# A change to a kernel

A Trainium2 kernel in raw Bass. Each change is traced through the code before it is run; then its result is given, and at the end why.

## The inputs

From the reference program:

~~~python
D_MODEL = 1024
BATCH = 1
SEQ = 2048
DEPTH = 1
CHUNK = 64
N_META = 16
D_MIX = 2 * D_MODEL
SB_WIDTH = D_MIX // 2
SB_HEAD_DIM = 64
SB_HEADS = SB_WIDTH // SB_HEAD_DIM
SB_QBLOCK = 128
SSD_WIDTH = D_MIX - SB_WIDTH
SSD_HEAD_DIM = 64
SSD_HEADS = SSD_WIDTH // SSD_HEAD_DIM
SSD_GROUPS = 2
SSD_HEADS_PER_GROUP = SSD_HEADS // SSD_GROUPS
SSD_STATE = 128
SSD_CONV = 4
SSD_XBC = SSD_WIDTH + 2 * SSD_GROUPS * SSD_STATE
IN_WIDTHS = (SB_WIDTH, SB_WIDTH, SB_WIDTH, SB_WIDTH, SSD_WIDTH, SSD_XBC, SSD_HEADS)
D_IN = sum(IN_WIDTHS)
EPS = 1e-5
DT_MIN = 1e-3
DT_MAX = 1e-1
kernel_name = "hybrid_stickbreak_ssd_block"
_drawn_inputs = setup_inputs
def setup_inputs(seed: int = 0) -> dict:
    key = jax.random.key(seed)
    ks = jax.random.split(key, 13)
    nrm = jax.random.normal
    x = nrm(ks[0], (BATCH, SEQ, D_MODEL), jnp.float32)
    meta_tokens = nrm(ks[1], (N_META, D_MODEL), jnp.float32)
    norm_w = 1.0 + 0.02 * nrm(ks[2], (DEPTH, D_MODEL), jnp.float32)
    w_in = nrm(ks[3], (DEPTH, D_MODEL, D_IN), jnp.float32) * D_MODEL ** -0.5
    conv_w = nrm(ks[4], (DEPTH, SSD_CONV, SSD_XBC), jnp.float32) * SSD_CONV ** -0.5
    conv_b = 0.02 * nrm(ks[5], (DEPTH, SSD_XBC), jnp.float32)
    dt0 = jnp.exp(jax.random.uniform(ks[6], (DEPTH, SSD_HEADS), jnp.float32,
                                     minval=math.log(DT_MIN), maxval=math.log(DT_MAX)))
    dt_bias = dt0 + jnp.log(-jnp.expm1(-dt0))
    a_log = jnp.log(jax.random.uniform(ks[7], (DEPTH, SSD_HEADS), jnp.float32, minval=1.0, maxval=16.0))
    d_skip = 1.0 + 0.1 * nrm(ks[8], (DEPTH, SSD_HEADS), jnp.float32)
    sb_norm_w = 1.0 + 0.02 * nrm(ks[9], (DEPTH, SB_WIDTH), jnp.float32)
    ssd_norm_w = 1.0 + 0.02 * nrm(ks[10], (DEPTH, SSD_WIDTH), jnp.float32)
    w_out = nrm(ks[11], (DEPTH, D_MIX, D_MODEL), jnp.float32) * D_MIX ** -0.5
    final_norm_w = 1.0 + 0.02 * nrm(ks[12], (D_MODEL,), jnp.float32)
    return {"x": x, "meta_tokens": meta_tokens, "norm_w": norm_w, "w_in": w_in,
            "conv_w": conv_w, "conv_b": conv_b, "dt_bias": dt_bias, "a_log": a_log,
            "d_skip": d_skip, "sb_norm_w": sb_norm_w, "ssd_norm_w": ssd_norm_w,
            "w_out": w_out, "final_norm_w": final_norm_w}
def setup_inputs(seed=0):
    import zlib
    import numpy as np
    out = dict(_drawn_inputs(seed))
    spreads = {}
    factors = {'meta_tokens': 2.964,
     'conv_b': 3.799,
     'sb_norm_w': 5.717,
     'ssd_norm_w': 5.745,
     'final_norm_w': 2.892}
    for name, (base, spread) in spreads.items():
        noise = np.random.default_rng([zlib.crc32(name.encode()), seed]).standard_normal(out[name].shape)
        drawn = base * np.exp(spread * noise) if base else spread * noise
        out[name] = jnp.asarray(drawn.astype(out[name].dtype))
    for name, factor in factors.items():
        out[name] = (out[name] * factor).astype(out[name].dtype)
    return out
~~~

## The kernel

This version passes the check below. Parts that the changes do not touch are left out, as marked.

~~~python
from contextlib import ExitStack
import concourse.bass as bass
from concourse import mybir
ALU = mybir.AluOpType
ACT = mybir.ActivationFunctionType
F32 = mybir.dt.float32
F32R = mybir.dt.float32r
BF16 = mybir.dt.bfloat16
P = 128
D = 1024
KB = D // P
SEQ = 2048
META = 16
T = META + SEQ
NT = SEQ // P
W = 512
NW = SEQ // W
HEAD = 64
HEADS = 16
PAIRS = HEADS // 2
STATE = 128
GROUPS = 2
HPG = HEADS // GROUPS
CONV = 4
XBC = D + 2 * GROUPS * STATE
XB = XBC // P
EPS = 1e-5
START = 4
MB = 2 * KB
Q_SCALE = HEAD ** -0.5
NEVER = -(2.0 ** 100)
class Memory:
# ... lines 33 to 38 left out
        for n, sem in enumerate(self.semaphores):
# ... lines 40 to 44 left out
    def sbuf(self, name, shape, dt=F32):
        return self.ctx.enter_context(self.nc.sbuf_tensor(name, shape, dt))
    def psum(self, name, shape, dt=F32):
        return self.ctx.enter_context(self.nc.psum_tensor(name, shape, dt))
    def sem(self, name):
        self.semaphores.append(self.nc.alloc_semaphore(name))
        return self.semaphores[-1]
    def sems(self, name, n):
        return [self.sem(f"{name}_{i}") for i in range(n)]
    def adopt(self, early):
        self.semaphores.extend(early.semaphores)
class Early:
    def __init__(self, nc, ctx):
        self.nc, self.ctx, self.semaphores = nc, ctx, []
    def sbuf(self, name, shape, dt=F32):
        return self.ctx.enter_context(self.nc.sbuf_tensor(name, shape, dt))
    def sem(self, name):
        self.semaphores.append(self.nc.alloc_semaphore(name))
        return self.semaphores[-1]
    def sems(self, name, n):
        return [self.sem(f"{name}_{i}") for i in range(n)]
def spread(column_block, n):
    return column_block.unsqueeze(2).to_broadcast([column_block.shape[0], column_block.shape[1], n])
class Front:
    def __init__(self, nc, ctx, norm_w, w_dt, dt_rows):
        self.norm_w, self.w_dt, self.dt_rows = norm_w, w_dt, dt_rows
        def sbuf(name, shape, dt=F32):
            return ctx.enter_context(nc.sbuf_tensor(name, shape, dt))
        self.half = sbuf("f_half", [P, 2, KB, W])
# ... lines 74 to 81 left out
def norm_start(nc, x, meta, front, dt_tok):
    with ExitStack() as ctx:
        m = Memory(nc, ctx)
        SLOTS = 4
        PTS = 3
# ... lines 87 to 192 left out
        def _(pe):
# ... lines 194 to 196 left out
            def turn(t):
# ... lines 198 to 201 left out
                for b in range(KB):
                    last = nc.tensor.transpose(pt[t % PTS][:, b, 0:n], xn[s][0:n, b * P:(b + 1) * P], ident[0:n, 0:n])
                last.then_inc(turned, 1)
            def dt_parts(t):
# ... lines 206 to 209 left out
                for k in range(KB):
                    j = k % 4
                    last = nc.tensor.matmul(pparts[32 * j:32 * (j + 1), 0:n], wd[:, k, :], target(t)[:, k, :],
# ... lines 213 to 227 left out
def front_stage(nc, x, w_pairs, conv_wb, front, dt_tok, scratch):
# ... lines 229 to 246 left out
    FRAMES = LEAD + META
# ... lines 248 to 292 left out
    def conv_steps():
        done, count = {}, 0
# ... lines 295 to 303 left out
    with ExitStack() as ctx:
        m_ = Memory(nc, ctx)
        half, meta_u, ident, fold, nw, power, wd = (front.half, front.meta_u, front.ident, front.fold, front.nw,
# ... lines 307 to 331 left out
        sums, left_hi, left_lo = m_.sem("f_sums"), m_.sem("f_left_hi"), m_.sem("f_left_lo")
# ... lines 333 to 449 left out
        def _(pe):
            BANKS = (bank_x, bank_z, bank_y, bank_x, bank_y, bank_z, bank_y)
# ... lines 452 to 460 left out
            def multiply(m):
# ... lines 462 to 479 left out
                for k in range(KH):
                    if first:
                        await_right_low(pe, p, i, k)
                    for lhs, rhs in ((hi, t_hi[i]), (hi, t_lo[i]), (lo, t_hi[i])):
                        last = nc.tensor.matmul(BANKS[i][:, :], lhs[:, k, :], rhs[:, k, :],
# ... lines 485 to 487 left out
            def side_parts(n):
# ... lines 489 to 496 left out
                for k in range(KB):
                    j = k % 4
                    if SIDE[n] == "meta":
                        last = nc.tensor.matmul(side[32 * j:32 * (j + 1), 0:2 * P], meta_u[:, k, :],
                                                wst[n % 2][:, k, :, :].rearrange("p b c -> p (b c)"),
                                                start=(k < 4), stop=(k >= 4), skip_group_check=True)
                    else:
                        last = nc.tensor.matmul(side[32 * j:32 * (j + 1), 0:P], wd[:, k, :],
# ... lines 505 to 507 left out
            def side_fold(n):
                pe.wait_ge(side_kept, START + SIDE_AT[n] + 1)
                if SIDE[n] == "norm":
                    last = nc.tensor.matmul(side[:, 2 * P:2 * P + HEADS], parts[:, 0:P], fold[:, :], start=True, stop=True)
                elif kind(n) == "v":
                    last = nc.tensor.matmul(side[0:META, 2 * P:4 * P], fold[:, :], parts[:, :], start=True, stop=True)
                else:
                    for b in range(2):
                        last = nc.tensor.matmul(side[:, 2 * P + b * META:2 * P + (b + 1) * META],
                                                parts[:, b * P:(b + 1) * P], fold[:, :], start=True, stop=True)
                last.then_inc(side_second, 1)
            def turn_x(n):
# ... lines 520 to 522 left out
                for b in range(KB):
                    last = nc.tensor.transpose(pt[:, b, :], row[1][:, FRAMES + b * P:FRAMES + (b + 1) * P], ident[:, :])
                last.then_inc(turned, 1)
            def turn_values(n, c):
# ... lines 527 to 537 left out
                for b in range(4):
                    last = nc.tensor.transpose(turn_v[:, b, :], raw[:, b * P:(b + 1) * P], ident[:, :])
# ... lines 540 to 565 left out
        def _(act):
# ... lines 567 to 582 left out
            def finish(n, c):
                name = kind(n)
                scale = Q_SCALE if name == "q" else 1.0
# ... lines 586 to 606 left out
                else:
                    await_out(act, n, c, "high")
                    high, low = out_tile(n, c, "high"), out_tile(n, c, "low")
                    if c == 0:
# ... lines 611 to 614 left out
                        nc.scalar.activation(high[:, lead:lead + W].bitcast(F32R), bank_x[:, :], ACT.Copy,
                                             scale=scale).then_inc(act_out, 1)
                    else:
                        act.wait_ge({3: c22_ready, 1: c12_ready, 2: c21_ready}[c], START + n + 1)
                        nc.scalar.activation(high[:, 0:lead + W].bitcast(F32R), low[:, 0:lead + W], ACT.Copy,
                                             scale=scale).then_inc(act_out, 1)
# ... lines 621 to 766 left out
        def _(dve):
# ... lines 768 to 785 left out
            def low(n, c):
                scale = Q_SCALE if kind(n) == "q" else 1.0
# ... lines 788 to 813 left out
            def tap_step(out, shifted, blk, tap):
# ... lines 815 to 817 left out
                else:
                    dve.wait_ge(conv_step, START + conv_count[0])
                    done = nc.vector.scalar_tensor_tensor(out=out, in0=shifted, scalar=taps[:, blk, tap:tap + 1],
# ... lines 821 to 860 left out
            def finish_side(n):
                dve.wait_ge(side_second, START + SIDE_AT[n] + 1)
                if SIDE[n] == "norm":
                    done = nc.vector.tensor_tensor(dt_tok[:, 1 + norm_tile(n), 0, :], side[:, 2 * P:2 * P + HEADS],
# ... lines 865 to 886 left out
            def softplus(step):
# ... lines 888 to 892 left out
                else:
# ... lines 894 to 898 left out
                    nc.vector.tensor_tensor(dta, dt, front.rate[:, :].unsqueeze(1).to_broadcast([P, NT + 1, HEADS]),
                                            ALU.mult).then_inc(dt_step, 1)
# ... lines 901 to 983 left out
def over_heads(columns, n):
    return columns.unsqueeze(2).to_broadcast([columns.shape[0], columns.shape[1], n])
class ScanEarly(Early):
    def __init__(self, nc, ctx, scratch, d_cols):
        super().__init__(nc, ctx)
        self.scratch, self.d_cols = scratch, d_cols
        self.upper, self.later = self.sbuf("s_upper", [P, P]), self.sbuf("s_later", [P, P])
        self.ones, self.ident = self.sbuf("s_ones", [P, P]), self.sbuf("s_ident", [P, P])
# ... lines 992 to 997 stand in the diff
        sp.dma_start(self.xc[s][:, :, :], self.scratch["xbc"][:, :, bass.ds(i * (2 * P) + (s * P + META), P)]
                     .rearrange("b p t -> p b t")).then_inc(self.xc_loaded[s], 16)
# ... lines 1000 to 1005 stand in the diff
        for s in range(2):
            self.load_zt(sp, s, 0)
        sp.dma_start(self.d_col[:, :], self.d_cols).then_inc(self.d_loaded, 16)
    def constants(self, pool):
        nc = self.nc
        for tile in (self.upper, self.later):
            nc.gpsimd.memset(tile[:, :], 1.0).then_inc(self.filled, 1)
        nc.gpsimd.memset(self.ident[:, :], 0.0).then_inc(self.filled, 1)
        nc.gpsimd.memset(self.ones[:, :], 1.0).then_inc(self.made, 1)
        pool.wait_ge(self.filled, 3)
        nc.gpsimd.affine_select(out=self.upper[:, :], in_=self.upper[:, :], compare_op=ALU.is_ge, fill=0.0, base=0,
                                pattern=[[1, P]], channel_multiplier=-1).then_inc(self.made, 1)
        nc.gpsimd.affine_select(out=self.later[:, :], in_=self.later[:, :], compare_op=ALU.is_gt, fill=0.0, base=0,
                                pattern=[[-1, P]], channel_multiplier=1).then_inc(self.made, 1)
        nc.gpsimd.affine_select(out=self.ident[:, :], in_=self.ident[:, :], compare_op=ALU.not_equal, fill=1.0,
                                base=0, pattern=[[-1, P]], channel_multiplier=1).then_inc(self.made, 1)
def scan_start(nc, scratch, dt_tok, state, scan, attention):
    with ExitStack() as ctx:
        m = Memory(nc, ctx)
        xc = m.sbuf("s0_xc", [P, KB + GROUPS, META])
        ident = m.sbuf("s0_ident", [P, P])
        ones, later = m.sbuf("s0_ones", [META, META]), m.sbuf("s0_later", [META, META])
        b_tok = m.sbuf("s0_b", [META, GROUPS, STATE])
        decay = m.sbuf("s0_decay", [META, HEADS])
        xdt, xde = m.sbuf("s0_xdt", [META, D]), m.sbuf("s0_xde", [META, D])
        px = m.psum("s0_px", [META, KB, P])
# ... lines 1032 to 1037 stand in the diff
        summed, state_ready = m.sem("s0_summed"), m.sem("s0_state_ready")
        m.start()
        block = ctx.enter_context(nc.Block())
        @block.sync
# ... lines 1042 to 1050 stand in the diff
            nc.gpsimd.affine_select(out=ident[:, :], in_=ident[:, :], compare_op=ALU.not_equal, fill=1.0,
# ... lines 1052 to 1061 stand in the diff
                nc.tensor.transpose(px[:, b, :], xc[:, b, :], ident[:, :])
            for g in range(GROUPS):
                nc.tensor.transpose(pb[:, g, :], xc[:, KB + g, :], ident[:, :])
            nc.tensor.matmul(pd[:, :], later[:, :], dt_tok[0:META, 0, 1, :], start=True, stop=True).then_inc(turned, 1)
            pe.wait_ge(b_ready, START + 1)
            pe.wait_ge(xde_ready, START + 1)
            for g in range(GROUPS):
                last = nc.tensor.matmul(ps[:, g, :], b_tok[:, g, :], xde[:, g * W:(g + 1) * W], start=True, stop=True)
# ... lines 1070 to 1080 stand in the diff
                                    over_heads(dt_tok[0:META, 0, 0, :], HEAD), ALU.mult).then_inc(xdt_ready, 1)
            dve.wait_ge(xdt_ready, START + 1)
            dve.wait_ge(decay_ready, START + 1)
            nc.vector.tensor_tensor(xde[:, :].rearrange("p (h c) -> p h c", h=HEADS),
                                    xdt[:, :].rearrange("p (h c) -> p h c", h=HEADS),
                                    over_heads(decay[:, :], HEAD), ALU.mult).then_inc(xde_ready, 1)
            dve.wait_ge(summed, START + 1)
            nc.vector.tensor_copy(state[:, :, :], ps[:, :, :]).then_inc(state_ready, 1)
def scan_stage(nc, scratch, dt_tok, state, scan, attention):
    with ExitStack() as ctx:
        m = Memory(nc, ctx)
        GB = KB // GROUPS
        m.adopt(scan)
# ... lines 1094 to 1102 stand in the diff
        xde = [m.sbuf(f"s_xde{g}", [P, W]) for g in range(GROUPS)]
        yo = [m.sbuf(f"s_yo{g}", [P, W]) for g in range(GROUPS)]
        ysum = [m.sbuf(f"s_ysum{g}", [P, W]) for g in range(GROUPS)]
        xd = [m.sbuf(f"s_xd{g}", [P, GB, P]) for g in range(GROUPS)]
        yt = [m.sbuf(f"s_yt{g}", [P, GB, P]) for g in range(GROUPS)]
# ... lines 1108 to 1122 stand in the diff
        y_turned, xd_ready, yt_ready, gated_ready = (per_unit(n) for n in ("y_turned", "xd_ready", "yt_ready", "gated_ready"))
        stored = m.sems("s_stored", GROUPS)
        m.start()
        block = ctx.enter_context(nc.Block())
# ... lines 1127 to 1136 stand in the diff
            def step(i, j):
                for ahead, do in stages:
                    shift, unit = (j + ahead) // EACH, (j + ahead) % EACH
                    at = i + shift if shift else i
                    if not isinstance(at, int) or 0 <= at <= LAST:
                        do(unit // GROUPS, unit % GROUPS, at)
            for j in range(-2, EACH):
                step(0, j)
            with eng.Fori(1, LAST) as i:
                for j in range(EACH):
                    step(i, j)
            for j in range(EACH + 1):
                step(LAST, j)
        @block.sync
        def _(sp):
            def store(s, g, i):
                sp.wait_ge(gated_ready[s][g], i + 1 + START)
                sp.dma_start(scratch["mixed"][KB + g * GB:KB + (g + 1) * GB, :, bass.ds(i * (2 * P) + s * P, P)]
# ... lines 1155 to 1160 stand in the diff
                        sp.wait_ge(xd_ready[s][1], i + 1 + START)
                        scan.load_xc(sp, s, i + 1)
                    store(s, 1, i)
                    if more:
                        scan.load_zt(sp, s, i + 1)
            with sp.Fori(0, PAIRS_OF_CHUNKS - 1) as i:
                step(i, True)
            attention.loads(sp)
            step(PAIRS_OF_CHUNKS - 1, False)
            for g in range(GROUPS):
                sp.wait_ge(stored[g], 16 * NT + START)
        @block.gpsimd
# ... lines 1173 to 1182 stand in the diff
                nc.gpsimd.tensor_tensor(xd[g][:, :, :], xc[s][:, g * GB:(g + 1) * GB, :],
                                        spread(d_col[:, g * GB:(g + 1) * GB], P), ALU.mult).then_inc(xd_ready[s][g], 1)
            def gate(s, g, i):
                pool.wait_ge(zt_loaded[s], i * 16 + 16 + START)
                pool.wait_ge(yt_ready[s][g], i + 1 + START)
# ... lines 1188 to 1194 stand in the diff
            def front(s, g, i):
                if g == 0:
                    pe.wait_ge(xc_loaded[s], i * 16 + 16 + START)
                    pe.wait_ge(b_ready[1 - s], i + s + START)
                    pe.wait_ge(cbm_ready[1 - s], i + s + START)
                    for q in range(GROUPS):
                        nc.tensor.transpose(pbc[:, q, :], xc[s][:, KB + q, :], ident[:, :])
                    for q in range(GROUPS):
# ... lines 1203 to 1225 stand in the diff
                    last = nc.tensor.transpose(pyd[:, b * P:(b + 1) * P], ysum[g][:, b * P:(b + 1) * P], ident[:, :])
                last.then_inc(y_turned[s][g], 1)
            def multiply(s, g, i):
                ps, pg, count = before(s, g, i)
                pe.wait_ge(state_ready[1 - s][g], i + s + START)
                pe.wait_ge(yo_ready[ps][pg], count + START)
                nc.tensor.matmul(pyo[:, :], xc[s][:, KB + GROUPS + g, :], state[:, g, :],
                                 start=True, stop=True).then_inc(off_done[s][g], 1)
                pe.wait_ge(b_ready[s], i + 1 + START)
                pe.wait_ge(xde_ready[s][g], i + 1 + START)
                pe.wait_ge(state_ready[ps][pg], count + START)
                nc.tensor.matmul(pst[:, :], b_tok[s][:, g, :], xde[g][:, :], start=True, stop=True).then_inc(st_done[s][g], 1)
                pe.wait_ge(m_ready[s][g], i + 1 + START)
                pe.wait_ge(yt_ready[ps][pg], count + START)
                for h in range(HPG):
                    last = nc.tensor.matmul(pyd[:, h * HEAD:(h + 1) * HEAD], mt[g][:, h, :],
                                            xdt[g][:, h * HEAD:(h + 1) * HEAD], start=True, stop=True)
                last.then_inc(diag_done[s][g], 1)
            pipeline(pe, (1, front), (-1, turn), (0, multiply))
        @block.scalar
        def _(act):
            def front(s, g, i):
                if g == 0:
# ... lines 1249 to 1268 stand in the diff
                    nc.vector.tensor_tensor(cbm[s][:, :, :], pbc[:, GROUPS:2 * GROUPS, :],
                                            upper[:, :].unsqueeze(1).to_broadcast([P, GROUPS, P]),
# ... lines 1271 to 1296 stand in the diff
            def sum_y(s, g, i):
                dve.wait_ge(diag_done[s][g], i + 1 + START)
                dve.wait_ge(yo_ready[s][g], i + 1 + START)
                dve.wait_ge(y_turned[1 - s][g], i + s + START)
                nc.vector.tensor_tensor(ysum[g][:, :], yo[g][:, :], pyd[:, :], ALU.add).then_inc(ysum_ready[s][g], 1)
            def add_skip(s, g, i):
                dve.wait_ge(y_turned[s][g], i + 1 + START)
                dve.wait_ge(xd_ready[s][g], i + 1 + START)
# ... lines 1305 to 1307 left out
            pipeline(dve, (1, inputs), (-1, add_skip), (0, states), (1, weights), (0, sum_y))
# ... lines 1309 to 1315 left out
class AttentionEarly(Early):
    def __init__(self, nc, ctx, scratch):
        super().__init__(nc, ctx)
        self.scratch = scratch
        def ring(name, n, shape, dt=F32):
            return [self.sbuf(f"a_{name}{r}", list(shape), dt) for r in range(n)]
        self.k_high, self.k_low = ring("k_high", 2, (P, T), F32R), ring("k_low", 2, (P, T), F32R)
        self.v = ring("v", 2, (P, NT + 1, P))
        self.q_high, self.q_low = ring("q_high", 2, (P, W), F32R), ring("q_low", 2, (P, W), F32R)
        self.gate = ring("gate", 2, (P, W))
# ... lines 1326 to 1328 left out
        self.zeroed, self.made = self.sem("a_zeroed"), self.sem("a_made")
        self.k_loaded = [self.sems(f"k_loaded{slot}", 2) for slot in range(2)]
        self.v_loaded = self.sems("v_loaded", 2)
        self.q_loaded, self.gate_loaded = self.sems("q_loaded", 2), self.sems("gate_loaded", 2)
    def load_keys(self, sp, pair, part):
        slot = pair % 2
        t0, t1 = ((0, W + META), (W + META, T))[part]
        for tile, name in ((self.k_high, "k_hi"), (self.k_low, "k_lo")):
            sp.dma_start(tile[slot][:, t0:t1].bitcast(F32),
                         self.scratch[name][pair, :, t0:t1]).then_inc(self.k_loaded[slot][part], 16)
    def load_values(self, sp, pair):
# ... lines 1340 to 1342 left out
        sp.dma_start(self.v[slot][0:META, NT, :],
                     self.scratch["v"][SEQ:T, pair * P:(pair + 1) * P]).then_inc(self.v_loaded[slot], 16)
    def load_queries(self, sp, ch):
        pair, c, r = ch // NW, ch % NW, ch % 2
        for tile, name in ((self.q_high, "q_hi"), (self.q_low, "q_lo")):
            sp.dma_start(tile[r][:, :].bitcast(F32),
                         self.scratch[name][pair, :, c * W:(c + 1) * W]).then_inc(self.q_loaded[r], 16)
    def load_gate(self, sp, ch):
        pair, c, r = ch // NW, ch % NW, ch % 2
        sp.dma_start(self.gate[r][:, :], self.scratch["gate"][pair, :, c * W:(c + 1) * W]).then_inc(self.gate_loaded[r], 16)
# ... lines 1353 to 1360 left out
    def constants(self, pool):
        nc = self.nc
        for tile in (self.ident, self.ident16, self.never):
            nc.gpsimd.memset(tile[:, :], 0.0).then_inc(self.zeroed, 1)
        pool.wait_ge(self.zeroed, 3)
        for tile in (self.ident, self.ident16):
            nc.gpsimd.affine_select(out=tile[:, :], in_=tile[:, :], compare_op=ALU.not_equal, fill=1.0, base=0,
                                    pattern=[[-1, P]], channel_multiplier=1).then_inc(self.made, 1)
        nc.gpsimd.affine_select(out=self.never[:, :], in_=self.never[:, :], compare_op=ALU.is_gt, fill=NEVER, base=0,
                                pattern=[[-1, P]], channel_multiplier=1).then_inc(self.made, 1)
def attention_stage(nc, scratch, early, late):
# ... lines 1372 to 1376 left out
    KEEPS, RS, AS, ATS = 3, 6, 10, 3
# ... lines 1378 to 1400 left out
    BY_REAL = [n for n in range(N) if not is_tail(n)]
# ... lines 1402 to 1407 left out
    GROUP = [group(n) for n in range(N)]
    def member(n, qi):
        first, count = GROUP[n]
# ... lines 1411 to 1426 left out
    with ExitStack() as ctx:
# ... lines 1428 to 1431 left out
        k_high, k_low, q_high, q_low, v, gate = early.k_high, early.k_low, early.q_high, early.q_low, early.v, early.gate
# ... lines 1433 to 1441 left out
        ones = m_.psum("a_ones", [P, W])
        filled, made, ones_ready = m_.sem("a_filled"), early.made, m_.sem("ones_ready")
# ... lines 1444 to 1486 left out
        def _(pe):
# ... lines 1488 to 1516 left out
            def turn_block(m):
                first, count = GROUP[m]
                _, j, first_q, rows = block_of(m)
                last = first + count - 1
# ... lines 1521 to 1562 left out
        def _(act):
            nc.scalar.preload_act_table_set("sigmoid_and_others")
            def sigmoids(n):
# ... lines 1566 to 1568 left out
                for tile, scale, done in ((keep, -1.0, keep_ready), (beta, 1.0, beta_ready)):
# ... lines 1570 to 1574 left out
                    nc.scalar.activation(tile[side(n) % KEEPS][:, :, lo:lo + tn], z[n % 2][:, :, 0:tn], ACT.Sigmoid,
                                         scale=scale).then_inc(done, 1)
# ... lines 1577 to 1584 left out
        def _(dve):
# ... lines 1586 to 1588 left out
            def scan(n, *heads):
# ... lines 1590 to 1623 left out
        def _(pool):
# ... lines 1625 to 1629 left out
            def weigh(n):
                r = REAL[n]
                tn = mult_width(n)
                if r >= AS:
                    first, count = GROUP[BY_REAL[r - AS]]
# ... lines 1635 to 1648 left out
        self.scratch, self.w_out = scratch, w_out
# ... lines 1650 to 1668 left out
def output_stage(nc, scratch, x, group_w, final_w, out, early):
    with ExitStack() as ctx:
# ... lines 1671 to 1683 left out
        ones, power = m.sbuf("o_ones", [P, 1]), m.sbuf("o_power", [P, 2])
# ... lines 1685 to 1691 left out
        made, gw_loaded, fw_loaded = m.sem("o_made"), m.sem("gw_loaded"), m.sem("fw_loaded")
# ... lines 1693 to 1709 left out
        def pipeline(eng, front, back, prepare=lambda k: None):
            front(0, 0)
            for k in range(MB):
                prepare(k)
                if k == KB:
                    front(1, 0)
            def body(i, more):
                if not (isinstance(i, int) and i == 0):
                    front(1, i)
                back(0, i)
                if more:
                    front(0, i + 1)
                back(1, i)
            body(0, True)
            with eng.Fori(1, LOOPS - 1) as i:
                body(i, True)
            body(LOOPS - 1, False)
# ... lines 1727 to 1771 left out
        def _(pe):
            pe.wait_ge(made, START + 2)
            def back(s, i):
                pe.wait_ge(var_ready[1 - s], i + s + START)
                for q in range(2):
                    pe.wait_ge(reduced[s][q], i + 1 + START)
                    last = nc.tensor.matmul(pss[:, q:q + 1], sq_sum[s][:, q, :], ones[:, :], start=True, stop=True)
                last.then_inc(ssq_ready[s], 1)
# ... lines 1780 to 1803 left out
        def _(act):
            def prepare(k):
                act.wait_ge(w_loaded[k % STAGES], 16 * (k // STAGES + 1) + START)
                nc.scalar.activation(w_hi[:, k, :], staging[k % STAGES][:, :], ACT.Copy).then_inc(w_high, 1)
            def front(s, i):
# ... lines 1809 to 1818 left out
                nc.scalar.activation(g_hi[s][:, :, :], g[s][:, :, :], ACT.Copy).then_inc(g_high[s], 1)
# ... lines 1820 to 1825 left out
        def _(dve):
# ... lines 1827 to 1831 left out
            def front(s, i):
# ... lines 1833 to 1838 left out
                nc.vector.tensor_tensor(g[s][:, :, :], g[s][:, :, :], spread(gw[:, :], P), ALU.mult).then_inc(weighed[s], 1)
# ... lines 1840 to 1842 left out
            def back(s, i):
                dve.wait_ge(ssq_ready[s], i + 1 + START)
                nc.vector.tensor_scalar(var[s][:, :], pss[:, :], 1.0 / D, EPS, ALU.mult, ALU.add).then_inc(var_ready[s], 1)
# ... lines 1846 to 1848 left out
                for n in range(NH):
                    cols = slice(n * W, (n + 1) * W)
                    dve.wait_ge(acc_ready[s][n][0], i + 1 + START)
                    nc.vector.scalar_tensor_tensor(out=y[s][:, cols], in0=acc[n][0][:, :], scalar=rstd[s][:, 0:1],
                                                   in1=h[s][:, cols], op0=ALU.mult, op1=ALU.add).then_inc(half_added[s][n], 1)
                    dve.wait_ge(half_added[s][n], i + 1 + START)
                    dve.wait_ge(acc_ready[s][n][1], i + 1 + START)
                    nc.vector.scalar_tensor_tensor(out=y[s][:, cols], in0=acc[n][1][:, :], scalar=rstd[s][:, 1:2],
                                                   in1=y[s][:, cols], op0=ALU.mult, op1=ALU.add).then_inc(added[s][n], 1)
                dve.wait_ge(f_ssq_ready[s], i + 1 + START)
                nc.vector.tensor_scalar(f_var[s][:, :], f_ssq[s][:, :], 1.0 / D, EPS, ALU.mult,
                                        ALU.add).then_inc(f_var_ready[s], 1)
                dve.wait_ge(f_rstd_ready[s], i + 1 + START)
                if isinstance(i, int) and i == 0 and s == 0:
                    dve.wait_ge(fw_loaded, START + 16)
                nc.vector.scalar_tensor_tensor(out=y[s][:, :], in0=y[s][:, :], scalar=f_rstd[s][:, :], in1=fw[:, :],
                                               op0=ALU.mult, op1=ALU.mult).then_inc(y_ready[s], 1)
# ... lines 1866 to 1872 stand in the diff
        with ExitStack() as of_front:
            front = Front(nc, of_front, norm_w, w_dt, dt_rows)
            norm_start(nc, x, meta, front, dt_tok)
            front_stage(nc, x, w_pairs, conv_wb, front, dt_tok, scratch)
        output = OutputEarly(nc, ctx, scratch, w_out)
        with ExitStack() as of_attention:
            attention = AttentionEarly(nc, of_attention, scratch)
            with ExitStack() as of_scan:
                scan = ScanEarly(nc, of_scan, scratch, d_cols)
                state = of_scan.enter_context(nc.sbuf_tensor("state", [P, GROUPS, W], F32))
                scan_start(nc, scratch, dt_tok, state, scan, attention)
                scan_stage(nc, scratch, dt_tok, state, scan, attention)
            attention_stage(nc, scratch, attention, output)
        output_stage(nc, scratch, x, group_w, final_w, out, output)
def kernel(x, meta_tokens, norm_w, w_in, conv_w, conv_b, dt_bias, a_log, d_skip, sb_norm_w, ssd_norm_w, w_out,
# ... lines 1888 to 1891 left out
    def rows(a, b):
        return np.asarray(a).reshape(b, P).T
    w = np.asarray(w_in)[0]
    edges = np.cumsum([0, D, D, D, D, D, XBC, HEADS])
    q, k, v, sb_gate, z, xbc, dt = (w[:, a:b] for a, b in zip(edges[:-1], edges[1:]))
# ... lines 1897 to 1900 left out
    arrays = {
# ... lines 1902 to 1904 left out
        "w_pairs": pairs(np.concatenate([blocks(a) for a in (k, q, sb_gate, z, xbc, v)])),
        "w_dt": np.concatenate([dt, np.zeros_like(dt)], axis=1).reshape(KB, P, 2 * HEADS).transpose(1, 0, 2),
        "conv_wb": np.concatenate([np.asarray(conv_w)[0], np.asarray(conv_b)]).T.reshape(XB, P, CONV + 1).transpose(1, 0, 2),
        "dt_rows": np.stack([np.asarray(dt_bias)[0], np.asarray(a_log)[0]]),
        "d_cols": rows(np.repeat(np.asarray(d_skip)[0], HEAD), KB),
# ... lines 1910 to 1921 left out
~~~

## The check

Each version is built for the chip and then run in the instruction-level simulator with its race detector on. The run must end, and the outputs must be finite and agree with the reference within bounds. A version can fail by a data race, a semaphore race, a deadlock, NaN or inf, wrong values, a read of memory that it has not written, or a refusal by the build. The simulator fills memory that was never written with NaN and refuses most reads of bytes that still belong to an earlier tile.

## Change 1, to the kernel above

~~~diff
--- before.py
+++ after.py
@@ -992,6 +992,10 @@
         self.d_col = self.sbuf("s_d_col", [P, KB])
         self.xc = [self.sbuf(f"s_xc{s}", [P, XB, P]) for s in range(2)]
         self.zt = [self.sbuf(f"s_zt{s}", [P, KB, P]) for s in range(2)]
+        self.sums = self.sbuf("s_sums", [P, 3, NT, HEADS])
+        self.minus = self.sbuf("s_minus", [P, NT, HEADS])
+        self.cum = [[self.sbuf(f"s_cum{s}{g}", [P, HPG, P]) for g in range(GROUPS)] for s in range(2)]
+        self.cum_loaded = [self.sems(f"s_cum_loaded{s}", GROUPS) for s in range(2)]
         self.d_loaded, self.filled, self.made = self.sem("d_loaded"), self.sem("s_filled"), self.sem("s_made")
         self.xc_loaded, self.zt_loaded = self.sems("xc_loaded", 2), self.sems("zt_loaded", 2)
     def load_xc(self, sp, s, i):
@@ -1000,6 +1004,9 @@
     def load_zt(self, sp, s, i):
         sp.dma_start(self.zt[s][:, :, :], self.scratch["gate"][KB:MB, :, bass.ds(i * (2 * P) + s * P, P)]
                      .rearrange("b p t -> p b t")).then_inc(self.zt_loaded[s], 16)
+    def load_cum(self, sp, s, g, i):
+        sp.dma_start(self.cum[s][g][:, :, :], self.scratch["cum"][bass.ds(i * 2 + s, 1), g * HPG:(g + 1) * HPG, :]
+                     .to_broadcast([P, HPG, P])).then_inc(self.cum_loaded[s][g], 16)
     def loads(self, sp):
         for s in range(2):
             self.load_xc(sp, s, 0)
@@ -1032,6 +1039,12 @@
         pb = m.psum("s0_pb", [META, GROUPS, P])
         pd = m.psum("s0_pd", [META, HEADS])
         ps = m.psum("s0_ps", [P, GROUPS, W])
+        psums = m.psum("s0_psums", [P, 4, NT * HEADS])
+        steps = m.sbuf("s0_steps", [P, NT, HEADS])
+        by_step = [m.sbuf(f"s0_by_step{b}", [P, P]) for b in range(2)]
+        steps_ready, cum_done, sums_done, cum_ready, cum_stored = (m.sem(f"s0_{n}") for n in (
+            "steps_ready", "cum_done", "sums_done", "cum_ready", "cum_stored"))
+        sums_ready = m.sem("s0_sums_ready")
         loaded, made, ready = m.sem("s0_loaded"), m.sem("s0_made"), m.sem("s0_ready")
         turned, decay_ready, b_ready, xdt_ready, xde_ready = (m.sem(f"s0_{n}") for n in (
             "turned", "decay_ready", "b_ready", "xdt_ready", "xde_ready"))
@@ -1042,9 +1055,18 @@
         def _(sp):
             sp.dma_start(xc[:, :, :], scratch["xbc"][0:KB + GROUPS, :, 0:META]
                          .rearrange("b p t -> p b t")).then_inc(loaded, 16)
+            sp.wait_ge(cum_ready, START + 2)
+            for b in range(2):
+                sp.dma_start(scratch["cum"][b * (NT // 2):(b + 1) * (NT // 2), :, :].rearrange("t h l -> (t h) l"),
+                             by_step[b][:, :]).then_inc(cum_stored, 16)
             scan.loads(sp)
+            sp.wait_ge(cum_stored, START + 32)
+            for s in range(2):
+                for g in range(GROUPS):
+                    scan.load_cum(sp, s, g, 0)
         @block.gpsimd
         def _(pool):
+            scan.constants(pool)
             nc.gpsimd.memset(ident[:, :], 0.0).then_inc(made, 1)
             nc.gpsimd.memset(ones[:, :], 1.0).then_inc(made, 1)
             pool.wait_ge(made, START + 2)
@@ -1052,10 +1074,20 @@
                                     base=0, pattern=[[-1, P]], channel_multiplier=1).then_inc(ready, 1)
             nc.gpsimd.affine_select(out=later[:, :], in_=ones[:, :], compare_op=ALU.is_gt, fill=0.0, base=0,
                                     pattern=[[-1, META]], channel_multiplier=1).then_inc(ready, 1)
-            scan.constants(pool)
             attention.constants(pool)
         @block.tensor
         def _(pe):
+            pe.wait_ge(scan.made, 4)
+            pe.wait_ge(steps_ready, START + 1)
+            for b in range(2):
+                last = nc.tensor.matmul(psums[:, 3, b * P:(b + 1) * P],
+                                        steps[:, b * (NT // 2):(b + 1) * (NT // 2), :].rearrange("p t h -> p (t h)"),
+                                        scan.upper[:, :], start=True, stop=True)
+            last.then_inc(cum_done, 1)
+            for q, lhs in enumerate((scan.upper, scan.later, scan.ones)):
+                last = nc.tensor.matmul(psums[:, q, :], lhs[:, :], steps[:, :, :].rearrange("p t h -> p (t h)"),
+                                        start=True, stop=True)
+            last.then_inc(sums_done, 1)
             pe.wait_ge(ready, START + 2)
             pe.wait_ge(loaded, START + 16)
             for b in range(KB):
@@ -1070,11 +1102,20 @@
             last.then_inc(summed, 1)
         @block.scalar
         def _(act):
+            act.wait_ge(cum_done, START + 1)
+            for b in range(2):
+                nc.scalar.copy(by_step[b][:, :], psums[:, 3, b * P:(b + 1) * P]).then_inc(cum_ready, 1)
+            act.wait_ge(sums_done, START + 1)
+            nc.scalar.activation(scan.minus[:, :, :].rearrange("p t h -> p (t h)"), psums[:, 0, :], ACT.Copy,
+                                 scale=-1.0).then_inc(sums_ready, 1)
+            nc.scalar.activation(scan.sums[:, :, :, :].rearrange("p q t h -> p q (t h)"), psums[:, 0:3, :],
+                                 ACT.Exp).then_inc(sums_ready, 1)
             act.wait_ge(turned, START + 1)
             nc.scalar.activation(decay[:, :], pd[:, :], ACT.Exp).then_inc(decay_ready, 1)
             nc.scalar.activation(b_tok[:, :, :], pb[:, :, :], ACT.Copy).then_inc(b_ready, 1)
         @block.vector
         def _(dve):
+            nc.vector.tensor_copy(steps[:, :, :], dt_tok[:, 1:NT + 1, 1, :]).then_inc(steps_ready, 1)
             dve.wait_ge(turned, START + 1)
             nc.vector.tensor_tensor(xdt[:, :].rearrange("p (h c) -> p h c", h=HEADS),
                                     px[:, :, :].rearrange("p b (h c) -> p (b h) c", h=2),
@@ -1094,9 +1135,7 @@
         upper, later, ones, ident, d_col, xc, zt = (scan.upper, scan.later, scan.ones, scan.ident, scan.d_col, scan.xc,
                                                     scan.zt)
         b_tok = [m.sbuf(f"s_b{s}", [P, GROUPS, STATE]) for s in range(2)]
-        expo = [m.sbuf(f"s_expo{s}", [P, 3, HEADS]) for s in range(2)]
         cbm = [m.sbuf(f"s_cbm{s}", [P, GROUPS, P]) for s in range(2)]
-        ua = [m.sbuf(f"s_ua{g}", [P, HPG, P]) for g in range(GROUPS)]
         decay = [m.sbuf(f"s_decay{g}", [P, HPG, P]) for g in range(GROUPS)]
         mt = [m.sbuf(f"s_mt{g}", [P, HPG, P]) for g in range(GROUPS)]
         xdt = [m.sbuf(f"s_xdt{g}", [P, W]) for g in range(GROUPS)]
@@ -1108,15 +1147,12 @@
         gated = [m.sbuf(f"s_gated{g}", [P, GB, P]) for g in range(GROUPS)]
         px = m.psum("s_px", [P, GB, P])
         pbc = m.psum("s_pbc", [P, 2 * GROUPS, P])
-        pc = m.psum("s_pc", [P, 3, HEADS])
-        pseg = m.psum("s_pseg", [P, HPG, P])
         pyo, pyd, pst = m.psum("s_pyo", [P, W]), m.psum("s_pyd", [P, W]), m.psum("s_pst", [P, W])
         def per_unit(name):
             return [m.sems(f"{name}{s}", GROUPS) for s in range(2)]
         d_loaded, made, xc_loaded, zt_loaded = scan.d_loaded, scan.made, scan.xc_loaded, scan.zt_loaded
-        bc_ready, sums_ready = m.sems("bc_ready", 2), m.sems("sums_ready", 2)
-        b_ready, expo_ready, cbm_ready = m.sems("b_ready", 2), m.sems("expo_ready", 2), m.sems("cbm_ready", 2)
-        x_turned, ua_ready, seg_ready, decay_ready = (per_unit(n) for n in ("x_turned", "ua_ready", "seg_ready", "decay_ready"))
+        bc_ready, b_ready, cbm_ready = m.sems("bc_ready", 2), m.sems("b_ready", 2), m.sems("cbm_ready", 2)
+        x_turned, decay_ready = per_unit("x_turned"), per_unit("decay_ready")
         xdt_ready, xde_ready, m_ready = (per_unit(n) for n in ("xdt_ready", "xde_ready", "m_ready"))
         off_done, st_done, diag_done = (per_unit(n) for n in ("off_done", "st_done", "diag_done"))
         yo_ready, decayed, state_ready, ysum_ready = (per_unit(n) for n in ("yo_ready", "decayed", "state_ready", "ysum_ready"))
@@ -1127,10 +1163,20 @@
         PAIRS_OF_CHUNKS = NT // 2
         def before(s, g, i):
             return (s, 0, i + 1) if g else (1 - s, 1, i + s)
+        def heads(tile):
+            return tile[:, :].rearrange("p (h c) -> p h c", h=HPG)
         def dt_of(i, s, which, g):
             if isinstance(i, int):
                 return dt_tok[:, 1 + 2 * i + s, which, g * HPG:(g + 1) * HPG]
             return dt_tok[:, bass.ds(i * 2 + (1 + s), 1), which, g * HPG:(g + 1) * HPG].rearrange("p o h -> p (o h)")
+        def sums_of(i, s, which, hs):
+            if isinstance(i, int):
+                return scan.sums[:, which, 2 * i + s, hs]
+            return scan.sums[:, which, bass.ds(i * 2 + s, 1), hs].rearrange("p o h -> p (o h)")
+        def minus_of(i, s, h):
+            if isinstance(i, int):
+                return scan.minus[:, 2 * i + s, h:h + 1]
+            return scan.minus[:, bass.ds(i * 2 + s, 1), h:h + 1].rearrange("p o h -> p (o h)")
         def pipeline(eng, *stages):
             EACH = 2 * GROUPS
             LAST = PAIRS_OF_CHUNKS - 1
@@ -1155,6 +1201,10 @@
                              .rearrange("b p t -> p b t"), gated[g][:, :, :]).then_inc(stored[g], 16)
             def step(i, more):
                 for s in range(2):
+                    if more:
+                        for g in range(GROUPS):
+                            sp.wait_ge(decay_ready[s][g], i + 1 + START)
+                            scan.load_cum(sp, s, g, i + 1)
                     store(s, 0, i)
                     if more:
                         sp.wait_ge(off_done[s][1], i + 1 + START)
@@ -1173,10 +1223,17 @@
         def _(pool):
             pool.wait_ge(made, START + 4)
             pool.wait_ge(d_loaded, START + 16)
-            def spread_steps(s, g, i):
-                pool.wait_ge(seg_ready[1 - s][g], i + s + START)
-                nc.gpsimd.tensor_tensor(ua[g][:, :, :], upper[:, :].unsqueeze(1).to_broadcast([P, HPG, P]),
-                                        over_heads(dt_of(i, s, 1, g), P), ALU.mult).then_inc(ua_ready[s][g], 1)
+            def to_end(s, g, i):
+                hs = slice(g * HPG, (g + 1) * HPG)
+                pool.wait_ge(xdt_ready[s][g], i + 1 + START)
+                pool.wait_ge(st_done[1 - s][g], i + s + START)
+                nc.gpsimd.tensor_tensor(heads(xde[g]), heads(xdt[g]), over_heads(sums_of(i, s, 1, hs), HEAD),
+                                        ALU.mult).then_inc(xde_ready[s][g], 1)
+            def fade(s, g, i):
+                hs = slice(g * HPG, (g + 1) * HPG)
+                pool.wait_ge(off_done[s][g], i + 1 + START)
+                own = state[:, g, :].rearrange("p (h c) -> p h c", h=HPG)
+                nc.gpsimd.tensor_tensor(own, own, over_heads(sums_of(i, s, 2, hs), HEAD), ALU.mult).then_inc(decayed[s][g], 1)
             def skip(s, g, i):
                 pool.wait_ge(xc_loaded[s], i * 16 + 16 + START)
                 pool.wait_ge(yt_ready[1 - s][g], i + s + START)
@@ -1188,7 +1245,7 @@
                 pool.wait_ge(stored[g], i * 32 + 16 * s + START)
                 nc.gpsimd.tensor_tensor(gated[g][:, :, :], yt[g][:, :, :], zt[s][:, g * GB:(g + 1) * GB, :],
                                         ALU.mult).then_inc(gated_ready[s][g], 1)
-            pipeline(pool, (2, spread_steps), (1, skip), (-1, gate))
+            pipeline(pool, (1, to_end), (0, fade), (1, skip), (-1, gate))
         @block.tensor
         def _(pe):
             pe.wait_ge(made, START + 4)
@@ -1203,23 +1260,11 @@
                         last = nc.tensor.matmul(pbc[:, GROUPS + q, :], xc[s][:, KB + q, :], xc[s][:, KB + GROUPS + q, :],
                                                 start=True, stop=True)
                     last.then_inc(bc_ready[s], 1)
-                    pe.wait_ge(expo_ready[1 - s], i + s + START)
-                    for n, lhs in enumerate((upper, later, ones)):
-                        rhs = (dt_tok[:, 1 + 2 * i + s, 1, :] if isinstance(i, int) else
-                               dt_tok[:, bass.ds(i * 2 + (1 + s), 1), 1, :].rearrange("p o h -> p (o h)"))
-                        last = nc.tensor.matmul(pc[:, n, :], lhs[:, :], rhs, start=True, stop=True)
-                    last.then_inc(sums_ready[s], 1)
                 ps, pg, count = before(s, g, i)
                 pe.wait_ge(xdt_ready[ps][pg], count + START)
                 for b in range(GB):
                     last = nc.tensor.transpose(px[:, b, :], xc[s][:, g * GB + b, :], ident[:, :])
                 last.then_inc(x_turned[s][g], 1)
-                pe.wait_ge(ua_ready[s][g], i + 1 + START)
-                pe.wait_ge(decay_ready[ps][pg], count + START)
-                for half in range(2):
-                    hs = slice(half * (HPG // 2), (half + 1) * (HPG // 2))
-                    last = nc.tensor.matmul(pseg[:, hs, :], later[:, :], ua[g][:, hs, :], start=True, stop=True)
-                last.then_inc(seg_ready[s][g], 1)
             def turn(s, g, i):
                 pe.wait_ge(ysum_ready[s][g], i + 1 + START)
                 for b in range(GB):
@@ -1249,20 +1294,17 @@
                     act.wait_ge(bc_ready[s], i + 1 + START)
                     act.wait_ge(st_done[s][1], i + START)
                     nc.scalar.activation(b_tok[s][:, :, :], pbc[:, 0:GROUPS, :], ACT.Copy).then_inc(b_ready[s], 1)
-                    act.wait_ge(sums_ready[s], i + 1 + START)
-                    act.wait_ge(decayed[s][1], i + START)
-                    nc.scalar.activation(expo[s][:, :, :], pc[:, :, :], ACT.Exp).then_inc(expo_ready[s], 1)
-                act.wait_ge(seg_ready[s][g], i + 1 + START)
+                act.wait_ge(scan.cum_loaded[s][g], i * 16 + 16 + START)
                 act.wait_ge(m_ready[1 - s][g], i + s + START)
-                nc.scalar.activation(decay[g][:, :, :], pseg[:, :, :], ACT.Exp).then_inc(decay_ready[s][g], 1)
+                for h in range(HPG):
+                    last = nc.scalar.activation(decay[g][:, h, :], scan.cum[s][g][:, h, :], ACT.Exp,
+                                                bias=minus_of(i, s, g * HPG + h))
+                last.then_inc(decay_ready[s][g], 1)
             pipeline(act, (1, front))
         @block.vector
         def _(dve):
             dve.wait_ge(made, START + 4)
-            def heads(tile):
-                return tile[:, :].rearrange("p (h c) -> p h c", h=HPG)
             def inputs(s, g, i):
-                hs = slice(g * HPG, (g + 1) * HPG)
                 if g == 0:
                     dve.wait_ge(bc_ready[s], i + 1 + START)
                     dve.wait_ge(b_ready[s], i + 1 + START)
@@ -1271,26 +1313,20 @@
                                             ALU.mult).then_inc(cbm_ready[s], 1)
                 dve.wait_ge(x_turned[s][g], i + 1 + START)
                 dve.wait_ge(diag_done[1 - s][g], i + s + START)
+                dve.wait_ge(xde_ready[1 - s][g], i + s + START)
                 nc.vector.tensor_tensor(heads(xdt[g]), px[:, :, :].rearrange("p b (h c) -> p (b h) c", h=2),
                                         over_heads(dt_of(i, s, 0, g), HEAD), ALU.mult).then_inc(xdt_ready[s][g], 1)
-                dve.wait_ge(xdt_ready[s][g], i + 1 + START)
-                dve.wait_ge(expo_ready[s], i + 1 + START)
-                dve.wait_ge(st_done[1 - s][g], i + s + START)
-                nc.vector.tensor_tensor(heads(xde[g]), heads(xdt[g]), over_heads(expo[s][:, 1, hs], HEAD),
-                                        ALU.mult).then_inc(xde_ready[s][g], 1)
             def weights(s, g, i):
                 dve.wait_ge(decay_ready[s][g], i + 1 + START)
                 dve.wait_ge(cbm_ready[s], i + 1 + START)
-                nc.vector.tensor_tensor(mt[g][:, :, :], decay[g][:, :, :],
-                                        cbm[s][:, g, :].unsqueeze(1).to_broadcast([P, HPG, P]),
-                                        ALU.mult).then_inc(m_ready[s][g], 1)
+                nc.vector.scalar_tensor_tensor(out=mt[g][:, :, :], in0=decay[g][:, :, :], scalar=1.0,
+                                               in1=cbm[s][:, g, :].unsqueeze(1).to_broadcast([P, HPG, P]),
+                                               op0=ALU.min, op1=ALU.mult).then_inc(m_ready[s][g], 1)
             def states(s, g, i):
                 hs = slice(g * HPG, (g + 1) * HPG)
                 dve.wait_ge(off_done[s][g], i + 1 + START)
-                nc.vector.tensor_tensor(heads(yo[g]), heads(pyo), over_heads(expo[s][:, 0, hs], HEAD),
+                nc.vector.tensor_tensor(heads(yo[g]), heads(pyo), over_heads(sums_of(i, s, 0, hs), HEAD),
                                         ALU.mult).then_inc(yo_ready[s][g], 1)
-                own = state[:, g, :].rearrange("p (h c) -> p h c", h=HPG)
-                nc.vector.tensor_tensor(own, own, over_heads(expo[s][:, 2, hs], HEAD), ALU.mult).then_inc(decayed[s][g], 1)
                 dve.wait_ge(decayed[s][g], i + 1 + START)
                 dve.wait_ge(st_done[s][g], i + 1 + START)
                 nc.vector.tensor_tensor(state[:, g, :], state[:, g, :], pst[:, :], ALU.add).then_inc(state_ready[s][g], 1)
@@ -1866,7 +1902,7 @@
             pipeline(dve, front, back, prepare)
 def hybrid_block(nc, x, meta, norm_w, w_pairs, w_dt, conv_wb, dt_rows, d_cols, group_w, w_out, final_w, out):
     shapes = {"k_hi": [PAIRS, P, T], "k_lo": [PAIRS, P, T], "q_hi": [PAIRS, P, SEQ], "q_lo": [PAIRS, P, SEQ],
-              "xbc": [XB, P, T], "gate": [MB, P, SEQ], "v": [T, D], "mixed": [MB, P, SEQ]}
+              "cum": [NT, HEADS, P], "xbc": [XB, P, T], "gate": [MB, P, SEQ], "v": [T, D], "mixed": [MB, P, SEQ]}
     scratch = {name: nc.dram_tensor(f"scratch_{name}", shape, F32, kind="Internal").ap() for name, shape in shapes.items()}
     with ExitStack() as ctx:
         dt_tok = ctx.enter_context(nc.sbuf_tensor("dt_tok", [P, NT + 1, 2, HEADS], F32))
~~~

### Trace

1. Hunks in order.
- ScanEarly: new SBUF `sums` [128,3,16,16], `minus` [128,16,16], four `cum` [128,8,128]; semaphores `cum_loaded[s][g]`; `load_cum` broadcasts one row of DRAM `cum` to 128 partitions.
- scan_start memory: PSUM `psums` [128,4,256], SBUF `steps`, `by_step[2]`; six new semaphores.
- scan_start sync: stores `by_step` to `scratch["cum"]`, then four `load_cum`.
- scan_start pool: `scan.constants` moves first.
- scan_start PE: five new matmuls into `psums`.
- scan_start ACT: two copies, `minus`, Exp into `sums`.
- scan_start DVE: copy into `steps`.
- scan_stage memory: `expo`, `ua`, `pc`, `pseg` and four semaphore sets go.
- Helpers `heads`, `sums_of`, `minus_of`.
- scan_stage sync: `load_cum` for trip i+1 behind `decay_ready`.
- Pool: `spread_steps` replaced by `to_end` and `fade`.
- PE: `pc` and `pseg` matmuls go, with waits on `expo_ready`, `ua_ready`, `decay_ready`.
- ACT: eight Exp with a pointer bias; waits on `sums_ready`, `decayed`, `seg_ready` go.
- DVE: `xde` and the state fade leave; `weights` gains `min` with 1.0.
- DRAM `cum` [16,16,128].

2. PSUM space in scan_start. `px` is 4096 B per partition (2 banks), `pb` 1024 B, `pd` 64 B, `ps` 4096 B (2), `psums` 4096 B (2). One bank each for `pb` and `pd` gives 8 of 8 banks; packed, 13376 of 16384 B. It fits. The allocator's alignment is not printed. The SBUF total cannot be formed from the printed lines.

3. Banks inside `psums`. Each q slice is 256 fp32, 1024 B. A bank is 2 KiB, so with a bank-aligned start q=0,1 lie in the first bank and q=2,3 in the second. PE issues: two matmuls into `psums[:, 3, ...]`, the second with `then_inc(cum_done, 1)`; then q=0 (`upper`), q=1 (`later`), q=2 (`ones`), the last with `sums_done`. No wait stands between `cum_done` and the q=2 matmul. ACT runs `act.wait_ge(cum_done, START + 1)` and then two `nc.scalar.copy(by_step[b], psums[:, 3, b * P:(b + 1) * P])`. Does anything keep these reads apart from the write of `psums[:, 2, :]`? ACT waits on `sums_done` only after the copies, and PE never waits on `cum_ready`. Both cover all 128 partitions, so all four quadrants. The Trainium skill, "PSUM — Partial Sum Buffer", states that a TensorE write and a ScalarE read on one bank and quadrant collide even at disjoint columns, and that the hardware does not arbitrate. The read of q=3 and the write of q=2 are unordered in one bank. An unaligned start still leaves q=3 sharing a bank with q=2, unless the start sits 1024 B past a boundary. This does not close.

4. The written-bits. Every new matmul has `start=True, stop=True`; the q=2 matmul clears bits over the bank, not data, and nothing accumulates. The values in q=3 survive.

5. The remaining `psums` reads. `minus` and `sums` are written after `act.wait_ge(sums_done, START + 1)`. Later PE work targets `px`, `pb`, `pd`, `ps`, separate tensors. `sums_ready` is incremented twice and never waited on; the readers of `sums` and `minus` are in the next block. The lines of `Memory` that order one stage after another are left out.

6. `pe.wait_ge(scan.made, 4)` carries no START. `scan.made` belongs to ScanEarly and is adopted only in scan_stage. The passing `pool.wait_ge(self.filled, 3)` inside `constants` shows such a semaphore counting from 0 in scan_start. `made` gets four increments: the `ones` memset and three `affine_select`. Only all four reach 4. In scan_stage `made` is waited at START + 4, which implies `m.start()` adds START to adopted semaphores; that line is left out.

7. `cum_loaded` counts. The load for i=0 is issued in scan_start and adds 16; ACT waits for `i * 16 + 16 + START`: 20 at i=0, 68 at i=3, 132 at i=7. Loads: one early plus seven in `step(i, True)` for i=0..6, total 128, plus START gives 132. The counts agree. The first loads are not waited on within scan_start, like `xc_loaded`; how the block end treats them is left out.

8. DRAM `cum`. Stores follow `cum_ready` at START + 2; loads follow `sp.wait_ge(cum_stored, START + 32)`, both stores complete. The matmul `steps.T @ upper` gives rows (t h), 8×16 = 128, columns l, matching `"t h l -> (t h) l"`. Index `i * 2 + s` peaks at 15.

9. Reuse of `cum[s][g]`. The reload waits `decay_ready[s][g]` at i+1+START, incremented on the last of the eight activations. That increment is the only one; the seven earlier activations write other slices of `decay[g]` on a strict FIFO queue. `m_ready[1 - s][g]` still guards the overwrite of `decay[g]`.

10. Values. `decay[p,h,l] = exp(cum[l] - cum[p])`, equal to the old segment sum for l ≥ p. For l < p the exponent is positive. With dt near 0.1 to 0.13, a rate up to 16 and 128 steps it can reach about 200, above 88, so `decay` can hold inf. `min(inf, 1.0)` is 1.0, and `cbm` is zero there through `upper`, so `mt` stays finite. An inf on the way is possible, in scan_stage, later than step 3.

11. Moved pool work. `to_end` reads `xdt[g]` after `xdt_ready[s][g]` and overwrites `xde[g]` after `st_done[1 - s][g]`; DVE's new `xde_ready[1 - s][g]` wait protects `xdt[g]`. `fade` waits `off_done[s][g]`, whose matmul waited `state_ready[1 - s][g]`, so the earlier add is complete. DVE adds after `decayed`. All pool operands are SBUF, which is legal.

12. Deadlock? Pool order at unit j: `to_end(j+1)`, `fade(j)`, `skip(j+1)`, `gate(j-1)`. `to_end(j+1)` needs `inputs(j+1)`, DVE's first stage at j, which needs `x_turned(j+1)`, `diag_done(j-1)` and `to_end(j-1)`. `fade(j)` needs `off_done(j)`, after PE's `turn(j-1)`, needing only step j-1 work. `states(j)` follows `add_skip(j-1)`. SP's wait on `decay_ready[s][1]` needs `m_ready[1-s][1]` from two units earlier and a load already issued one trip before. For i=0, s=0 the waits equal START and pass at once. No cycle is found.

13. Ranking. The bank sharing of step 3 is in scan_start, has no ordering on any schedule, and comes before the possible inf of step 10. A refusal of the broadcast DMA or the register-offset bias rests on unseen builder behaviour. The forecast is a PSUM bank conflict between ACT's copy of `psums[:, 3]` and PE's write of `psums[:, 2]`.

Verdict before the run: it fails with a data race (chance of passing: 27 in 100).

### Result

The version failed with a data race.

~~~text
PsumBankConflict: PSUM bank conflict (core 0): Activation READ(s0_psums) and the earlier PE WRITE(s0_psums) both use PSUM bank 7, partitions 0-31, and nothing orders them: the earlier instruction is PE instruction #4926 and engine Activation is only synchronized with PE instructions through #4923.
Prior Instruction I-12722 :  PE Matmult out=[dt.float32@s0_psums_set+512:[[1024, 128], [1, 256]]] in=[dt.float32@s0_steps_set:[[256, 128], [1, 256]], dt.float32@s_ones_set:[[128, 128], [1, 128]]] start_tensor_calc=True stop_tensor_calc=True tile_size=(128, 128) tile_position=(0, 0)  update:S[s0_sums_done]++1
Current Instruction I-12743 : ACT TensorCopy wait:S[s0_cum_done]>=5 out=[dt.float32@s0_by_step0_set:[[128, 128], [1, 128]]] in=[dt.float32@s0_psums_set+768:[[1024, 128], [1, 128]]]  update:S[s0_cum_ready]++1
~~~

## Trying a fix

Step 3 found it: ACT's first `nc.scalar.copy`, reading at `s0_psums_set+768` after `cum_done`>=5, shares bank 7 with the `scan.ones` write at +512, PE #4926; ACT knows PE only through #4923. Moving the `sums_done` wait above the copies supplies the order.

~~~diff
--- before.py
+++ after.py
@@ -1104,7 +1104,7 @@
         def _(act):
             act.wait_ge(cum_done, START + 1)
+            act.wait_ge(sums_done, START + 1)
             for b in range(2):
                 nc.scalar.copy(by_step[b][:, :], psums[:, 3, b * P:(b + 1) * P]).then_inc(cum_ready, 1)
-            act.wait_ge(sums_done, START + 1)
             nc.scalar.activation(scan.minus[:, :, :].rearrange("p t h -> p (t h)"), psums[:, 0, :], ACT.Copy,
                                  scale=-1.0).then_inc(sums_ready, 1)
~~~

`sums_done` is raised by the last matmul into `psums`, so every ACT read of that tensor now follows every PE write to it. PE reaches that matmul without waiting on ACT, so no cycle is added, and no count or space changes. What remains is whatever the first fault hid: inf inside `decay` before the `min`, or an order in `scan_stage`. The recount of its waits shows no gap, so a pass is likely. Chance of passing: 80 in 100.

The patched version produced NaN or inf.

~~~text
NonfiniteError: dt.float32@s_cum01_set+128:[[1024, 128], [1, 128]]_acted has 14 nonfinite elements, 0.08544921875%
~~~

### A second try, on top of the first

The bank conflict of the first try is gone; this fault hid behind it. The message names an activation result on `s_cum01` at +128, so s=0, g=1, h=1: 14 of 128*128 elements, 0.0854%, are nonfinite. That is the change's Exp of `scan.cum` with bias `minus_of`. Its exponent is cum[l] - cum[p], positive for l < p, and above about 88 it overflows fp32. The `min` with 1.0 in `weights` comes after the Exp, so it cannot prevent the inf. Step 10 saw this. The exponent has to be bounded before Exp. Relu of cum[p] - cum[l], then Exp with scale -1, gives min(cum[l] - cum[p], 0) on ACT alone. For that, `scan.minus` holds cum[p] itself, and a semaphore orders Exp after the eight Relus.

~~~diff
--- before.py
+++ after.py
@@ -1108,5 +1108,5 @@
                 nc.scalar.copy(by_step[b][:, :], psums[:, 3, b * P:(b + 1) * P]).then_inc(cum_ready, 1)
             nc.scalar.activation(scan.minus[:, :, :].rearrange("p t h -> p (t h)"), psums[:, 0, :], ACT.Copy,
-                                 scale=-1.0).then_inc(sums_ready, 1)
+                                 scale=1.0).then_inc(sums_ready, 1)
             nc.scalar.activation(scan.sums[:, :, :, :].rearrange("p q t h -> p q (t h)"), psums[:, 0:3, :],
                                  ACT.Exp).then_inc(sums_ready, 1)
@@ -1154,4 +1154,5 @@
         bc_ready, b_ready, cbm_ready = m.sems("bc_ready", 2), m.sems("b_ready", 2), m.sems("cbm_ready", 2)
         x_turned, decay_ready = per_unit("x_turned"), per_unit("decay_ready")
+        fall_ready = per_unit("fall_ready")
         xdt_ready, xde_ready, m_ready = (per_unit(n) for n in ("xdt_ready", "xde_ready", "m_ready"))
         off_done, st_done, diag_done = (per_unit(n) for n in ("off_done", "st_done", "diag_done"))
@@ -1298,7 +1299,9 @@
                 act.wait_ge(m_ready[1 - s][g], i + s + START)
                 for h in range(HPG):
-                    last = nc.scalar.activation(decay[g][:, h, :], scan.cum[s][g][:, h, :], ACT.Exp,
-                                                bias=minus_of(i, s, g * HPG + h))
-                last.then_inc(decay_ready[s][g], 1)
+                    nc.scalar.activation(decay[g][:, h, :], scan.cum[s][g][:, h, :], ACT.Relu,
+                                         bias=minus_of(i, s, g * HPG + h), scale=-1.0).then_inc(fall_ready[s][g], 1)
+                act.wait_ge(fall_ready[s][g], i * HPG + HPG + START)
+                nc.scalar.activation(decay[g][:, :, :], decay[g][:, :, :], ACT.Exp,
+                                     scale=-1.0).then_inc(decay_ready[s][g], 1)
             pipeline(act, (1, front))
         @block.vector
~~~

Exp now sees only exponents at or below zero, so no element overflows, and where l < p `decay` is 1 and `cbm` is zero. `fall_ready` gains eight per trip, matching `i * HPG + HPG + START`. `decay_ready` still follows every read of `cum`. Four semaphores are added, while the change removed twelve in this stage. The risks are Relu beside Exp in the simulator and an ordering fault in `scan_stage` not yet reached; neither is indicated by the printed lines. Chance of passing: 82 in 100.

The patched version passed the check.

The second run confirms that the bank conflict is gone; the last run confirms both repairs together. The patched version, not run on a chip, cures both faults. It gives up the copies' overlap with the three sum matmuls. The `cum_done` wait and the `min` in `weights` are now redundant, and `scan.minus` holds the sum itself, against its name. Making PE wait on `cum_ready` before the `ones` matmul is another place to mend the first fault.

## Why change 1 failed

The deciding rule comes from the Trainium skill, "PSUM — Partial Sum Buffer": two engines must be kept apart per bank and quadrant, even at disjoint columns. On a chip, overlapping accesses raise `PSUM_COLLISION`, and colliding reads mostly return wrong data.

Before the change, ACT read `pc` and `pseg` after the last matmul into each. The second rule is to bound an exponent before Exp; before the change `upper` and `later` made the exponent one sum of the steps after p up to l, empty for l <= p, and not a difference that changes sign.

The trace in hindsight. The forecast was right. Step 3 decided it, naming the exact pair of accesses.

One statement is too broad. Step 12 says "For i=0, s=0 the waits equal START and pass at once"; that holds for the `i + s + START` waits (4), while SP's `decay_ready[s][g]` wait is 5.

The first message settles step 2: the kernel builds, and bank 7 is in use. The failing version itself was built with the broadcast DMA and the register-offset bias, so the build doubts of step 13 fall. Steps 5, 6 and 7 rested on left-out lines, of `Memory` and of the block's end. Step 10 guessed the size of dt, but its inf is real: the second run shows that the check rejects the nonfinite Exp result itself, so a finite `mt` would not have been enough.

To carry over. When a change packs several matmul outputs into one PSUM tensor and reads one slice early, map each slice to its 2 KiB bank and check that every TensorE write to that bank and quadrant either comes before the read by the reader's wait or itself waits for the read, including writes to other columns issued after the signalling matmul. When it splits an exponent into a difference of sums that can exceed Exp's fp32 range, bound the difference before Exp: this check refuses the inf even where a later `min` removes it.
